# A change to a kernel

A Trainium2 kernel in raw Bass. Each change is traced through the code before it is run; then its result is given, and at the end why.

## The inputs

From the reference program:

~~~python
D_MODEL = 1024
BATCH = 1
SEQ = 512
DEPTH = 1
N_Q_HEADS = 8
N_KV_HEADS = 2
GROUP = N_Q_HEADS // N_KV_HEADS
HEAD_DIM = 64
ROT_DIM = HEAD_DIM // 4
ROPE_THETA = 500000.0
WINDOW = 128
ATTN_BLOCK = 128
ATTN_WIDTH = N_Q_HEADS * HEAD_DIM
KV_WIDTH = N_KV_HEADS * HEAD_DIM
HGRN_HEADS = 4
HGRN_KEY_DIM = 128
HGRN_VAL_DIM = 128
HGRN_KEY_WIDTH = HGRN_HEADS * HGRN_KEY_DIM
HGRN_WIDTH = HGRN_HEADS * HGRN_VAL_DIM
HGRN_CHUNK = 64
IN_SIZES = (ATTN_WIDTH, KV_WIDTH, KV_WIDTH,
            HGRN_KEY_WIDTH, HGRN_KEY_WIDTH, HGRN_WIDTH, HGRN_WIDTH,
            D_MODEL, D_MODEL)
IN_WIDTH = sum(IN_SIZES)
N_GROUPS = 4
EXPERTS_PER_GROUP = 8
N_EXPERTS = N_GROUPS * EXPERTS_PER_GROUP
TOP_K = 2
EXPERT_FF = 512
MOE_BLOCK = 128
NORM_EPS = 1e-6
CHUNK = 64
N_LEFT_CHUNKS = 8
BAND = (N_LEFT_CHUNKS + 1) * CHUNK
D_MIX = D_MODEL
D_ATTN = D_MIX // 2
N_HEADS = D_ATTN // HEAD_DIM
D_POOL = D_MIX - D_ATTN
POOL_WINDOWS = (2, 4, 8, 16)
N_POOL_GROUPS = len(POOL_WINDOWS)
def setup_inputs(seed=0):
    out = dict(first_inputs(seed))
    for name, value in second_inputs(seed + 1).items():
        if name != "x":
            out[name + "_2"] = value
    return out
def setup_inputs(seed=0):
    import zlib
    import numpy as np
    out = dict(_drawn_inputs(seed))
    spreads = {}
    factors = {'q_norm_w': 4.597,
     'k_norm_w': 7.335,
     'attn_sinks': 63.709,
     'hgrn_norm_w': 2.784,
     'b_router_group': 3.224,
     'q_norm_2': 7.971,
     'k_norm_2': 7.968}
    for name, (base, spread) in spreads.items():
        noise = np.random.default_rng([zlib.crc32(name.encode()), seed]).standard_normal(out[name].shape)
        drawn = base * np.exp(spread * noise) if base else spread * noise
        out[name] = __import__('jax').numpy.asarray(drawn.astype(out[name].dtype))
    for name, factor in factors.items():
        out[name] = (out[name] * factor).astype(out[name].dtype)
    return out
~~~

## The kernel

This version passes the check below. Parts that the changes do not touch are left out, as marked.

~~~python
from contextlib import ExitStack
import concourse.bass as bass
from concourse import mybir
ALU = mybir.AluOpType
ACT = mybir.ActivationFunctionType
AX = mybir.AxisListType
F32 = mybir.dt.float32
F32R = mybir.dt.float32r
I32 = mybir.dt.int32
U32 = mybir.dt.uint32
T, D, NB = 512, 1024, 4
EPS = 1e-6
# ... lines 13 to 29 left out
    def __init__(self, sem, by=1):
        self.sem, self.by, self.n, self.at, self.known = sem, by, 0, {}, False
# ... lines 32 to 35 left out
        self.at[key] = self.n
# ... lines 37 to 42 left out
    def wait_ge(self, sig, key):
        v = sig.value(key)
        if self.past.get(id(sig), 0) < v:
            self.past[id(sig)] = v
            self.e.wait_ge(sig.sem, v)
# ... lines 48 to 56 left out
        self.at = 0
        self.lo, self.hi = 0, 8
    def span(self, lo, hi):
        self.lo, self.hi, self.at = lo, hi, lo
    def take(self, n=1):
        for _ in range(16):
# ... lines 63 to 68 left out
        self.at = b + n if b + n < self.hi else self.lo
# ... lines 70 to 83 left out
class Feed:
    def __init__(self, steps, units, first, ahead):
        self.steps, self.units, self.first, self.nh = steps, units, first, ahead
        self.split = self.taken = 0
        self.spread, self.rounded = False, False
    def split_hi(self):
        self.steps.append(("hi", self.first + self.split))
        self.rounded = True
# ... lines 92 to 94 left out
        self.rounded = False
    def split_to(self, j):
        while self.split < min(j, len(self.units)):
            self.split_hi()
            self.split_lo()
# ... lines 100 to 138 left out
    for half in range(2):
# ... lines 140 to 172 left out
        for _ in range(n):
# ... lines 174 to 179 left out
def dense_steps(S, feed, key, nu, nbk, order=None):
# ... lines 181 to 189 left out
def dense(*a):
    for _ in dense_steps(*a):
        pass
def staged(S, feed, key, order, ahead):
    for ui, i in order:
        for step in ahead.get((ui, i), ()):
            S.append(step)
            if step[0] == "split":
                S.pop()
                feed.split_to(feed.taken + step[1])
        assert feed.units[feed.taken + ui].key == key and feed.split > feed.taken + ui
        S.append(("mm", key, ui, i, feed.first + feed.taken + ui))
        if ui == max(q for q, _ in order):
            S.append(("ev", key, i))
    feed.taken += 1 + max(q for q, _ in order)
def norm_steps(name, tb):
# ... lines 206 to 221 stand in the diff
    banks.span(4, 8)
    def attention():
        S.append(("at_square",))
# ... lines 225 to 239 left out
        for it in range(10):
# ... lines 241 to 313 left out
        todo = [(h, lv) for h in range(4) for lv in range(8)]
# ... lines 315 to 345 left out
    feed.spread = True
    interleave(main, chain(attention(), hgrn()))
    feed.spread = False
# ... lines 349 to 366 left out
        at = S.index(("ev", ("wo", 0), i)) + 1
# ... lines 368 to 377 left out
        at = S.index(("ev", ("wo", 1), i)) + 1
# ... lines 379 to 404 left out
        for tb in blocks:
# ... lines 406 to 435 left out
    for step in norm_steps("ffn1", 0):
        S.append(step)
    feed.split_lo()
    S.extend(turn_steps("ffn1", 0, 4))
    S.append(("mm", ("ffn1", "g", 0, 0), 0, 0, feed.first))
    feed.split_to(2)
    S.extend(norm_steps("ffn1", 1))
    S.append(("mm", ("ffn1", "g", 0, 0), 1, 0, feed.first + 1))
    S.append(("ev", ("ffn1", "g", 0, 0), 0))
    S.extend(turn_steps("ffn1", 1, 6))
def with_opening(tail, opening):
# ... lines 447 to 449 left out
    hi, half, normed, lo = opening[:4]
# ... lines 451 to 459 left out
def first_gate_ffn(S, feed, pre, order):
    key = (pre, "g", 0, 0)
    a, b, c, d = order
    rest = [(0, c), (0, d), (1, c), (1, d)]
# ... lines 464 to 476 left out
        feed.taken = 2
    else:
        staged(S, feed, key, [(0, a), (0, b), (1, a), (1, b)] + rest,
               {(0, b): turn_steps(pre, c, 4), (1, a): turn_steps(pre, d, 6), (1, c): [("split", 3)]})
# ... lines 481 to 483 left out
    for half in range(2):
# ... lines 485 to 504 left out
        last[(2, 2)] = turn_steps(name, 1, 6) + [("split", 4)]
# ... lines 506 to 508 left out
def schedule_mixer2(S, feed, p4, first4, next_feed):
# ... lines 510 to 512 left out
           {(0, 0): [("split", 2)], (0, 1): turn_steps("n2", 2, 4), (1, 0): turn_steps("n2", 3, 6), (0, 2): [("m2_bias",)],
            (1, 2): [("split", 3)]})
    banks.span(4, 8)
    main = [dense_steps(S, feed, ("in2", c), 2, 4) for c in (1, 3, 2)]
    feed.spread = True
# ... lines 518 to 521 left out
                    S.extend({(0, 0): [("turn_rows", "ffn2", 3, 4)], (0, 1): norm_steps("ffn2", 1), (1, 0): [("turn_rows", "ffn2", 2, 6)],
                              (1, 1): [("half", "ffn2", 0)]}.get((c, half), []))
# ... lines 524 to 527 left out
    def turn(w):
        for j in range(4):
            b = banks.take()
            S.append(("m2_T", w, j, b))
            banks.give(b)
    def turned(n):
# ... lines 534 to 611 left out
        S.extend(norm_steps("ffn2", 3))
# ... lines 613 to 615 left out
        S.extend(norm_steps("ffn2", 2))
# ... lines 617 to 621 left out
def program(nc, I, out):
# ... lines 623 to 625 left out
    KB = 1024
    ring = base
    arena = base + 64 * KB
    def at(name, off, shape, dt=F32):
        n = 4
        for s in shape[1:]:
            n *= s
        o = arena + int(off * KB)
        assert o % 32 == 0 and o + n <= end, (name, off, n, end - arena)
        return nc.alloc_sbuf_tensor_at(name, shape, dt, offset=o)
    with ctx:
        sigs = []
        def sig(name, by=1):
            s = Sig(ctx.enter_context(nc.semaphore(name)), by)
            sigs.append(s)
            return s
        PS = ctx.enter_context(nc.psum_tensor("PS", [128, 8, 512], F32))
        raw = [nc.alloc_sbuf_tensor_at(f"raw{i}", [128, 2048], F32, offset=ring + i * 8 * KB) for i in range(4)]
        hi = [nc.alloc_sbuf_tensor_at(f"hi{i}", [128, 2048], F32R, offset=ring + (4 + i) * 8 * KB) for i in range(2)]
        lo = [nc.alloc_sbuf_tensor_at(f"lo{i}", [128, 2048], F32R, offset=ring + (6 + i) * 8 * KB) for i in range(2)]
# ... lines 646 to 652 left out
        x_sb = at("x_sb", 0, [128, NB, D])
        C1 = at("C1", 16, [128, NC1])
        SM = at("SM", 19.25, [128, 184])
        def cst(n):
            o, w = CW[n]
            return C1[:, o:o + w]
# ... lines 659 to 665 stand in the diff
        bfar = SM[:, 60:68]
        lbs = SM[:, 68:92]
        ss4, ms4, sd4, rs4 = (SM[:, 92 + 4 * i:96 + 4 * i] for i in range(4))
        gw = SM[:, 108:116]
        ws = SM[:, 140:148]
        hnw, hom = SM[:, 160:161], SM[:, 176:180]
        sh4, n2p = SM[:, 148:152], SM[:, 152:160]
        ssa, msa, warm = SM[:, 164:168], SM[:, 168:172], SM[:, 172:173]
# ... lines 674 to 678 left out
        xs1 = at("xs", 64, [128, NB, D])
        xTh, xTl = at("xTh", 32, [128, 8, T], F32R), at("xTl", 48, [128, 8, T], F32R)
# ... lines 681 to 689 left out
        sq = at("sq", 116, [128, 2, 640])
# ... lines 691 to 743 left out
        gm, gtop, m1, top1, m2, top2, gsum, e2, den = (rt(4) for _ in range(9))
        g1h, dlg = (rt(16).rearrange("p (b n) -> p b n", b=4) for _ in range(2))
        lsel, o1, l2, o2 = (rt(32).rearrange("p (b j) -> p b j", b=4) for _ in range(4))
        ls, *OO = (rt(128).rearrange("p (b g j) -> p b g j", b=4, g=4) for _ in range(3))
        Of = [o.rearrange("p b g j -> p b (g j)") for o in OO]
        cnt, mxn, stp, pf = rt(32), rt(1), rt(8), rt(1)
        gwv = gw.rearrange("p (b k) -> p b k", k=2)
# ... lines 751 to 757 stand in the diff
        xs2 = at("xs2", 32, [128, NB, D])
        xh2, xl2 = at("xh2", 48, [128, 8, T], F32R), at("xl2", 64, [128, 8, T], F32R)
        qn, kn, v2 = (at(n, 80 + 8 * i, [128, NB, 512]) for i, n in enumerate(("qn2", "kn2", "v2")))
# ... lines 761 to 766 left out
        qkw = SM[:, 173:175]
# ... lines 768 to 770 left out
        pTh, pTl = at("pTh", 48, [128, 4, T], F32R), at("pTl", 56, [128, 4, T], F32R)
        a2h, a2l = at("a2h", 64, [128, 4, T], F32R), at("a2l", 72, [128, 4, T], F32R)
# ... lines 773 to 784 stand in the diff
        p_mm, a_ev, v_ev = sig("p_product"), sig("a_evicted"), sig("v_evicted")
        p_at, a_at, v_at = sig("p_attn"), sig("a_attn"), sig("v_attn")
        p_hg, a_hg, v_hg, g_hg = sig("p_hgrn"), sig("a_hgrn"), sig("v_hgrn"), sig("g_hgrn")
        p_rt, a_rt, v_rt, g_rt = sig("p_route"), sig("a_route"), sig("v_route"), sig("g_route")
        p_m2, a_m2, v_m2, g_m2 = sig("p_mix2"), sig("a_mix2"), sig("v_mix2"), sig("g_mix2")
        class Moe:
            def __init__(self, n, loop):
                self.loop = loop
                self.w = [sig(f"{n}d_w{i}", 16) for i in range(12)] if loop else d_w
# ... lines 794 to 808 left out
        for group, first, n in ((p1, 0, len(p1)), (p2, first_moe, len(p2)), (p3, first3, len(p3)), (p5, first5, len(p5))):
# ... lines 810 to 845 left out
        before, experts, experts_again, after = [], [], [], []
# ... lines 847 to 853 left out
        schedule_ffn(after, feed3, "ffn1", (0, 1, 2, 3), "n2")
        schedule_mixer2(after, feed3, p4, first4, feed5)
        schedule_ffn(after, feed5, "ffn2", (3, 2, 1, 0), "final")
        n = next(j for j, q in enumerate(experts) if q[:3] == ("gu", "g", NP - 3))
        experts, experts_tail = experts[:n], experts[n:]
# ... lines 859 to 865 stand in the diff
            "final": ([ot[:, tb, :] for tb in range(NB)], None, None, (0, 1, 2, 3)),
        }
        def x_ready(port, name, tb, c):
            if name == "n1":
                port.wait_ge(d_x[tb], 0)
            elif name == "ffn1":
                port.wait_ge(main.v, ("x", NP - 1, tb, c))
            elif name == "ffn2":
                port.wait_ge(v_m2, ("x", tb, c))
            else:
                port.wait_ge(v_ev, (("ffn1" if name == "n2" else "ffn2", "d", 1, c), tb))
        def normed_rows(port, name, tb, k):
            if tb is None:
                tb = NORMS[name][3][3]
            port.wait_ge(a_norm, (name, "h", tb, k // 4))
            port.wait_ge(v_norm, (name, "l", tb, k // 4))
        def operand(key):
            n = key[0]
            if n in ("ba", "bh"):
                xh, xl = (aTh, aTl) if n == "ba" else (hTh, hTl)
                def ready(port, k, i):
                    port.wait_ge(a_hg, ("aT" if n == "ba" else "hTh", k))
                    port.wait_ge(v_hg, ("aTl" if n == "ba" else "hTl", k))
                return xh, xl, False, ready
            if n == "wo":
                def ready(port, k, i):
                    port.wait_ge(v_ev, ("mT", k))
                return mTh, mTl, True, ready
            if n == "in2":
                return xh2, xl2, key[1] != 3, lambda port, k, i: normed_rows(port, "n2", i if key[1] == 0 else None, k)
            if n in ("ffn1", "ffn2"):
                if key[1] == "d":
                    def ready(port, k, i):
                        if key[2] == 0 and k < 4:
                            port.wait_ge(v_ev, ("hT", n, NORMS[n][3][3]))
                        else:
                            port.wait_ge(v_ev, ("h", n, key[2], k))
# ... lines 903 to 912 stand in the diff
                if f * 128 < FCUTS[g][1]:
                    return h, f
            return None
        by_scalar = ("kv", "fh", "ih") + ZS
# ... lines 917 to 932 stand in the diff
            e.dma_start(POS[:, :], I["positions"]).then_inc(*d_const(3))
            e.dma_start(WQK[:, :, :].rearrange("p h d -> p (h d)"),
                        I["qk_norm"].partition_broadcast(128)[:, 0, :]).then_inc(*d_const(4))
            e.dma_start(hnw, I["hgrn_norm_w"].rearrange("o v -> v o")).then_inc(*d_const(5))
            for u in range(3, first3):
                for s, k in U[u].raw_free:
                    sp.wait_ge(s, k)
                load(u, d_w)
# ... lines 941 to 945 left out
            sp.wait_ge(v_ev, ("h", "ffn2", 1, 10))
            e.dma_start(FNB[:, :], I["final_norm_2"].partition_broadcast(128)[:, 0, :]).then_inc(*d_late(0))
            for tb in range(NB):
                for c in range(2):
                    sp.wait_ge(v_norm, ("final", "x", tb, c))
                    e.dma_start(out[0, tb * 128:tb * 128 + 128, c * 512:c * 512 + 512],
                                ot[:, tb, c * 512:c * 512 + 512]).then_inc(*d_out((tb, c)))
            sp.wait_ge(d_out, (NB - 1, 1))
# ... lines 954 to 963 left out
        def pool_program(pool):
# ... lines 965 to 975 left out
            def r_load():
                pool.wait_ge(v_hg, ("hTl", 3))
                e.dma_start(n2p[:, :], I["norm2_w"].rearrange("o (p k) -> p (o k)", k=8)).then_inc(*d_r(0))
                e.dma_start(WR[:, :, :], I["w_router"]).then_inc(*d_r(1))
# ... lines 980 to 1013 left out
        def pe_moe(pe, m, freed, todo):
            e = pe.e
            def taken(b):
                for s, k in freed.get(b, ()):
                    pe.wait_ge(s, k)
# ... lines 1019 to 1077 left out
            def back(i, tb, c, b):
# ... lines 1079 to 1084 left out
                freed[b] = [(m.v, ("x", i, tb, c))]
            todo.update({"cols": cols, "slots": slots_, "gu": gu, "turn_h": turn_h, "down": down, "combine": back, "back": back})
        def pe_program(pe):
            e = pe.e
            freed = {}
# ... lines 1090 to 1110 stand in the diff
                                        ident)
                    x.then_inc(*p_norm((name, tb, h)))
                    freed[b + h] = [(v_norm, (name, "l", tb, h))]
            def turn_hidden(n, i, b):
                pe.wait_ge(v_ev, ((n, "u", 0, 0), i))
                taken(b)
                for j in range(4):
                    x = e.transpose(PS[:, b, j * 128:j * 128 + 128], sg4[i][:, j * 128:j * 128 + 128], ident)
                x.then_inc(*p_norm(("hT", n, i)))
                freed[b] = [(v_ev, ("hT", n, i))]
# ... lines 1121 to 1128 stand in the diff
                o = PS[:, i, 0:q.n if still else 512]
                k0 = 4 * ui
                final = u + 1 == len(U) or U[u + 1].key != key
                for kk in range(q.kc):
# ... lines 1133 to 1138 stand in the diff
                        e.matmul(o, xh[:, k, c], l[:, kk, :], start=False, stop=False)
                        x = e.matmul(o, xl[:, k, c], h[:, kk, :], start=False, stop=s1)
                    else:
                        e.matmul(o, h[:, kk, c], xh[:, k, :], start=s0, stop=False)
                        e.matmul(o, h[:, kk, c], xl[:, k, :], start=False, stop=False)
                        x = e.matmul(o, l[:, kk, c], xh[:, k, :], start=False, stop=s1)
                x.then_inc(*p_mm((key, ui, i)))
            def ev(key, i):
                scalar = key[0] in by_scalar or (key[0] in ("ffn1", "ffn2") and key[1] == "g") or (key[0] == "in2" and key[1] != 0)
                freed[i] = [(a_ev if scalar else v_ev, (key, i))]
            def at_qT(j, b):
# ... lines 1150 to 1156 left out
            def at_kT(j, b):
# ... lines 1158 to 1163 left out
            def at_scores(it, b):
# ... lines 1165 to 1177 left out
            def at_turn(it, kb, b):
# ... lines 1179 to 1264 left out
            def route():
# ... lines 1266 to 1274 left out
                for q in range(NB):
                    x = e.matmul(PS[:, 2, 0:32], OU[:, 0:128], M[:, q, :], start=q == 0, stop=q == 3)
# ... lines 1277 to 1287 stand in the diff
                        todo[name](*a)
            pe_steps(before + experts)
            yield pe_steps, freed
            def m2_T(w, j, b):
                src = (qn, kn)[w]
                taken(b)
                for i in range(NB):
                    pe.wait_ge(v_m2, ("n1", w, i))
# ... lines 1296 to 1364 left out
        def act_moe(act, m, todo):
# ... lines 1366 to 1382 left out
            def down(i, b):
# ... lines 1384 to 1387 left out
                for h in range(2):
                    e.activation(YH[:, h, :], PS[:, b + h, :], ACT.Copy, scale=ws[:, i % 8:i % 8 + 1]).then_inc(*m.a(("YH", i, h)))
            todo.update({"cols": cols, "hidden": hidden, "turn_h": turn_h, "down": down})
        def act_program(act):
            e = act.e
            def rounded(u, part=None):
# ... lines 1394 to 1396 left out
                act.wait_ge(d_w[q.slot], u)
                for s, k in q.hl_free:
                    act.wait_ge(s, k)
                e.copy(q.hi[:, a:b], q.raw[:, a:b]).then_inc(*a_hi((u, 0) if part == 0 else u))
            def half(name, tb):
                x_ready(act, name, tb, 0)
                e.activation(NORMS[name][0][tb][:, 0:512], x_sb[:, tb, 0:512], ACT.Square,
                             accum_out=ssa[:, tb:tb + 1]).then_inc(*a_norm((name, "sqa", tb)))
            def normed(name, tb):
                c = slice(tb, tb + 1)
                x_ready(act, name, tb, 1)
                e.activation(NORMS[name][0][tb][:, 512:1024], x_sb[:, tb, 512:1024], ACT.Square,
                             accum_out=ss4[:, c]).then_inc(*a_norm((name, "sq", tb)))
                act.wait_ge(v_norm, (name, "ms", tb))
                e.activation(sd4[:, c], ms4[:, c], ACT.Sqrt).then_inc(*a_norm((name, "sd", tb)))
            def turned(name, tb, b):
                th = NORMS[name][1]
                for h in range(2):
                    act.wait_ge(p_norm, (name, tb, h))
                    if name == "ffn2":
                        act.wait_ge(p_m2, ("wo2", 0, 1, 1))
                    e.copy(th[:, 4 * h:4 * h + 4, tb * 128:tb * 128 + 128],
                           PS[:, b + h, :].rearrange("p (k t) -> p k t", k=4)).then_inc(*a_norm((name, "h", tb, h)))
            def turn_hidden(n, i, b):
                act.wait_ge(p_norm, ("hT", n, i))
                e.copy(fth[:, 0:4, i * 128:i * 128 + 128],
                       PS[:, b, :].rearrange("p (k t) -> p k t", k=4)).then_inc(*a_ev(("hT", n, i)))
            def table():
                e.activation(warm, ones[:, 0:1], ACT.Sqrt).then_inc(*a_norm("table"))
# ... lines 1426 to 1440 stand in the diff
                act.wait_ge(v_at, "cos")
                e.activation(COS[:, :, :], CS[:, :, :], ACT.Sin).then_inc(*a_at("cos"))
            def bounds():
# ... lines 1444 to 1448 left out
            def ev(key, i):
# ... lines 1450 to 1457 left out
                elif n == "qh":
                    e.activation(qh[:, i, :], o, ACT.Tanh, scale=0.5).then_inc(*a_ev(done))
                elif n == "fh":
                    e.activation(bb[:, i, :], o, ACT.Tanh, scale=0.5).then_inc(*a_ev(done))
                elif n == "ih":
                    e.copy(vh[:, i, :], o).then_inc(*a_ev(done))
                elif n == "gh":
                    act.wait_ge(a_at, "cos")
                    e.activation(gs[:, i, :], o, ACT.Tanh, scale=0.5).then_inc(*a_ev(done))
# ... lines 1467 to 1474 left out
                elif n == "bh":
                    c = key[1]
                    act.wait_ge(v_ev, ("m", c, i))
                    e.activation(mTh[:, 4 * c + i, :], zr[c][2 * i], ACT.Copy, scale=0.5).then_inc(*a_ev(("mT", 4 * c + i)))
# ... lines 1479 to 1498 left out
            def at_square():
# ... lines 1500 to 1507 left out
            def at_qT(j, b):
                act.wait_ge(p_at, ("qT", j))
                e.copy(qT[:, j, :], PS[:, b, :]).then_inc(*a_at(("qT", j)))
            def at_kT(j, b):
                act.wait_ge(p_at, ("kT", j))
                e.copy(kT[:, j, :], PS[:, b, :]).then_inc(*a_at(("kT", j)))
            def at_scores(it, b):
# ... lines 1515 to 1518 left out
                for q in range(4):
                    e.activation(s[:, q, :], s[:, q, :], ACT.Exp, bias=c[:, 12 + q:13 + q],
                                 accum_out=c[:, 8 + q:9 + q]).then_inc(*a_at(("exp", it, q)))
                e.activation(c[:, 4:8], c[:, 4:8], ACT.Exp).then_inc(*a_at(("es", it)))
            def at_turn(it, kb, b):
# ... lines 1524 to 1550 left out
            def hg_tail1(h):
# ... lines 1552 to 1558 left out
                e.activation(TK[:, :], TK[:, :], ACT.Exp, scale=-1.0).then_inc(*a_hg(("TK", h)))
# ... lines 1560 to 1570 left out
            def hg_out(h, bo):
                act.wait_ge(v_hg, ("ho", h))
                act.wait_ge(p_hg, ("KT", h))
                e.activation(TK[:, :], ho[:, h, :, :].rearrange("p c v -> p (c v)"), ACT.Square).then_inc(*a_hg(("sq", h)))
            def hg_var(a, b):
# ... lines 1576 to 1579 left out
                e.activation(hs, hs, ACT.Exp, scale=-0.5).then_inc(*a_hg(("he", a)))
            def hg_turn(h, b):
                act.wait_ge(p_hg, ("hT", h))
                e.activation(hTh[:, h, :], PS[:, b, :], ACT.Copy, scale=hnw).then_inc(*a_hg(("hTh", h)))
            def hn_half(tb):
                act.wait_ge(v_ev, (("wo", 0), tb))
                e.activation(sqd[:, tb, :], x_sb[:, tb, 0:512], ACT.Square, accum_out=sh4[:, tb:tb + 1]).then_inc(*a_norm(("hn", "half", tb)))
            def norm_hn(tb):
                act.wait_ge(v_ev, (("wo", 1), tb))
                e.activation(sqd[:, 4 + tb, :], x_sb[:, tb, 512:1024], ACT.Square, accum_out=ss4[:, tb:tb + 1]).then_inc(*a_norm(("hn", "sq", tb)))
                act.wait_ge(v_norm, ("hn", "ms", tb))
                e.activation(sd4[:, tb:tb + 1], ms4[:, tb:tb + 1], ACT.Sqrt).then_inc(*a_norm(("hn", "sd", tb)))
# ... lines 1592 to 1595 left out
            def hn_high(tb):
                act.wait_ge(v_norm, ("hn", "rs", tb))
                e.activation(hnh[:, tb, :].rearrange("t (k p) -> t k p", k=8), x_sb[:, tb, :].rearrange("t (p k) -> t k p", k=8),
                             ACT.Copy, scale=rs4[:, tb:tb + 1]).then_inc(*a_rt(("hnh", tb)))
            def route():
                act.wait_ge(v_rt, "dlg")
# ... lines 1602 to 1614 stand in the diff
                        todo[name](*a)
            act_steps(before + experts)
            yield act_steps, {}
            def m2_norm(w):
                src, qs = (qn, kn)[w], QS2[:, 32 * w:32 * w + 32]
                for i in range(NB):
# ... lines 1621 to 1623 left out
                    e.activation(s2[0][:, i, :], src[:, i, :], ACT.Square).then_inc(*a_m2(("sq", w, i)))
                act.wait_ge(v_m2, ("ms", w))
                e.activation(qs, qs, ACT.Sqrt).then_inc(*a_m2(("sd", w)))
            def m2_T(w, j, b):
                act.wait_ge(p_m2, ("T", w, j))
                act.wait_ge(d_b, "pool")
                e.activation((q2T, k2T)[w][:, j, :], PS[:, b, :], ACT.Copy, scale=qkw[:, w:w + 1]).then_inc(*a_m2(("T", w, j)))
            def m2_scores(n):
# ... lines 1632 to 1635 left out
                for q in range(4):
                    e.activation(s[:, q, :], s[:, q, :], ACT.Exp, bias=c[:, 4 + q:5 + q],
                                 accum_out=c[:, 8 + q:9 + q]).then_inc(*a_m2(("exp", n, q)))
# ... lines 1639 to 1649 left out
            def m2_pooled(gi, b):
                act.wait_ge(p_m2, ("pool", gi))
                act.wait_ge(p_mm, (("in2", 2), 1, 3))
                e.activation(pTh[:, gi, :], PS[:, b, :], ACT.Copy, scale=psc[:, gi:gi + 1]).then_inc(*a_m2(("pTh", gi)))
# ... lines 1654 to 1715 left out
        def dve_program(dve):
            e = dve.e
            def rest(u, part=None):
# ... lines 1719 to 1722 left out
                dve.wait_ge(a_hi, key)
                e.tensor_tensor(q.lo[:, a:b], q.raw[:, a:b], q.hi[:, a:b].bitcast(F32), ALU.subtract).then_inc(*v_lo(key))
            def half(name, tb):
                dve.wait_ge(a_norm, (name, "sqa", tb))
                e.tensor_scalar(msa[:, tb:tb + 1], ssa[:, tb:tb + 1], 1.0 / D, EPS, ALU.mult, ALU.add).then_inc(*v_norm((name, "msa", tb)))
            def normed(name, tb):
                c = slice(tb, tb + 1)
                dve.wait_ge(a_norm, (name, "sq", tb))
                dve.wait_ge(v_norm, (name, "msa", tb))
                e.scalar_tensor_tensor(out=ms4[:, c], in0=ss4[:, c], scalar=1.0 / D, in1=msa[:, c], op0=ALU.mult,
                                       op1=ALU.add).then_inc(*v_norm((name, "ms", tb)))
                dve.wait_ge(a_norm, (name, "sd", tb))
                e.reciprocal(rs4[:, c], sd4[:, c]).then_inc(*v_norm((name, "rs", tb)))
                dve.wait_ge(v_norm, (name, "rs", tb))
                if name == "final":
                    dve.wait_ge(d_late, 0)
                    for h in range(2):
                        f = slice(h * 512, h * 512 + 512)
                        e.scalar_tensor_tensor(out=ot[:, tb, f], in0=x_sb[:, tb, f], scalar=rs4[:, c], in1=FNB[:, f], op0=ALU.mult,
                                               op1=ALU.mult).then_inc(*v_norm((name, "x", tb, h)))
                    return
                dve.wait_ge(d_row[name], 0)
                e.scalar_tensor_tensor(out=NORMS[name][0][tb], in0=x_sb[:, tb, :], scalar=rs4[:, c], in1=rows[name][:, :], op0=ALU.mult,
                                       op1=ALU.mult).then_inc(*v_norm((name, "x", tb)))
            def turned(name, tb, b):
                _, th, tl, _ = NORMS[name]
                k, t = (slice(0, 4), slice(4, 8)), slice(tb * 128, tb * 128 + 128)
                for h in range(2):
                    dve.wait_ge(a_norm, (name, "h", tb, h))
                    e.tensor_tensor(tl[:, k[h], t], PS[:, b + h, :].rearrange("p (k t) -> p k t", k=4), th[:, k[h], t].bitcast(F32),
                                    ALU.subtract).then_inc(*v_norm((name, "l", tb, h)))
            def turn_hidden(n, i, b):
                t = slice(i * 128, i * 128 + 128)
                dve.wait_ge(a_ev, ("hT", n, i))
                e.tensor_tensor(ftl[:, 0:4, t], PS[:, b, :].rearrange("p (k t) -> p k t", k=4), fth[:, 0:4, t].bitcast(F32),
                                ALU.subtract).then_inc(*v_ev(("hT", n, i)))
            def norm(name, tb):
                c = slice(tb, tb + 1)
                dve.wait_ge(a_norm, (name, "sq", tb))
                e.tensor_scalar(ms4[:, c], ss4[:, c], 1.0 / D, EPS, ALU.mult, ALU.add).then_inc(*v_norm((name, "ms", tb)))
# ... lines 1763 to 1775 stand in the diff
                dve.wait_ge(v_at, "pf")
                e.tensor_tensor(ANG[:, :, :], bc(PF[:, :], 2, [128, 4, 8]), bc(cst("invf"), 1, [128, 4, 8]),
# ... lines 1778 to 1794 left out
                dve.wait_ge(v_at, "over")
                e.tensor_tensor(CS[:, :, :], CS[:, :, :], KF[:, :, :], ALU.add).then_inc(*v_at("cs2"))
# ... lines 1797 to 1802 stand in the diff
                e.tensor_tensor(le1, l1, lm, ALU.subtract).then_inc(*v_at("le1"))
                dve.wait_ge(a_at, "le0")
# ... lines 1805 to 1814 left out
                dve.wait_ge(d_const, 5)
                e.tensor_scalar(hnw, hnw, 0.5, None, ALU.mult).then_inc(*v_at("hnw"))
            def ev(key, i):
# ... lines 1818 to 1833 left out
                elif n == "bh":
# ... lines 1835 to 1843 left out
                    e.scalar_tensor_tensor(out=mTl[:, 4 * c + i, :], in0=z0, scalar=0.5, in1=mTh[:, 4 * c + i, :].bitcast(F32),
                                           op0=ALU.mult, op1=ALU.subtract).then_inc(*v_ev(("mT", 4 * c + i)))
# ... lines 1846 to 1868 left out
            def at_square():
# ... lines 1870 to 1882 left out
                e.tensor_tensor(qkn[:, i, :, :], qkn[:, i, :, :], WQK[:, :, :], ALU.mult).then_inc(*v_at(("n2", i)))
# ... lines 1884 to 1898 left out
            def at_scores(it, b):
# ... lines 1900 to 1955 left out
            def hg_scaled(h, lv):
                hw = 64 >> lv
                ev_ = E[(7 * h + lv) % 4][:, :].rearrange("p (n w) -> p n w", w=2 * hw)
                kv = kh[:, h, :].rearrange("p (n w) -> p n w", w=2 * hw)
# ... lines 1960 to 2067 left out
                e.tensor_tensor(eq, eq, bc(dec, 1, full), ALU.mult).then_inc(*v_rt((n, "order")))
# ... lines 2069 to 2072 left out
            def route():
# ... lines 2074 to 2102 left out
                e.tensor_tensor(dlg, lg, bc(gm, 2, [128, 4, 4]), ALU.subtract).then_inc(*v_rt("dlg"))
# ... lines 2104 to 2107 left out
                e.tensor_tensor(e2, m2, m1, ALU.subtract).then_inc(*v_rt("e2"))
# ... lines 2109 to 2122 left out
                e.tensor_copy(PI[:, 0:1], pf).then_inc(*v_rt("P"))
                for k in range(2):
# ... lines 2125 to 2138 stand in the diff
                        todo[name](*a)
            dve_steps(before + experts)
            yield dve_steps, {}
            def m2_norm(w):
                src, qs = (qn, kn)[w], QS2[:, 32 * w:32 * w + 32]
                for i in range(NB):
                    dve.wait_ge(a_m2, ("sq", w, i))
# ... lines 2146 to 2152 left out
                for i in range(NB):
                    v = src[:, i, :].rearrange("p (h d) -> p h d", h=8)
                    e.tensor_tensor(v, v, bc(qs[:, 8 * i:8 * i + 8], 2, [128, 8, 64]), ALU.mult).then_inc(*v_m2(("n1", w, i)))
            def m2_pool(gi):
# ... lines 2157 to 2178 left out
                e.scalar_tensor_tensor(out=dd[gi][:, 16:T], in0=cur[:, 32:16 + T], scalar=1.0 / (2 << gi), in1=up[:, gi, 32:16 + T],
                                       op0=ALU.mult, op1=ALU.subtract).then_inc(*v_m2(("mean", gi)))
                dve.wait_ge(v_m2, ("edge", gi))
                e.tensor_tensor(dd[gi][:, 0:16], dd[gi][:, 0:16], up[:, gi, 16:32], ALU.subtract).then_inc(*v_m2(("dd", gi)))
# ... lines 2183 to 2244 left out
        for _, whole, over in engines:
# ... lines 2246 to 2266 left out
        def run(e, name, whole, over):
            port = Port(e)
# ... lines 2269 to 2291 left out
        def _(e):
            run(e, *engines[0])
        @blk.scalar
        def _(e):
            run(e, *engines[1])
        @blk.vector
        def _(e):
            run(e, *engines[2])
        @blk.gpsimd
        def _(e):
            run(e, *engines[3])
        @blk.tensor
        def _(e):
            run(e, *engines[4])
def constants():
# ... lines 2307 to 2328 left out
    for lv in range(7):
        h = 64 >> lv
# ... lines 2331 to 2337 stand in the diff
    import numpy as np
    import concourse.bacc as bacc
    from concourse.bass_utils import run_bass_kernel_spmd as run
    arrays = {n: np.ascontiguousarray(inputs[n]) for n in NAMES}
# ... lines 2342 to 2347 left out
    def rows(a):
# ... lines 2349 to 2363 left out
    I = {n: nc.dram_tensor("in_" + n, a.shape, mybir.dt.from_np(a.dtype), kind="ExternalInput").ap()
# ... lines 2365 to 2369 left out
~~~

## The check

Each version is built for the chip and then run in the instruction-level simulator with its race detector on. The run must end, and the outputs must be finite and agree with the reference within bounds. A version can fail by a data race, a semaphore race, a deadlock, NaN or inf, wrong values, a read of memory that it has not written, or a refusal by the build. The simulator fills memory that was never written with NaN and refuses most reads of bytes that still belong to an earlier tile.

## Change 1, to the kernel above

~~~diff
--- before.py
+++ after.py
@@ -206,16 +206,27 @@
     return [("half", name, tb), ("normed", name, tb)]
 def turn_steps(name, tb, b):
     return [("turn_rows", name, tb, b), ("turned", name, tb, b)]
-def norm_order(S, feed, name, order):
-    for tb in order:
-        S.append(("norm", name, tb))
-    feed.split_to(feed.taken + 1)
-    S.append(("turn", name))
+def first_rows(S, feed):
+    def split(u):
+        S.extend([("hi", u), ("lo", u)])
+        feed.split += 1
+    S.append(("warm",))
+    S.append(("norm", "n1", 0))
+    S.extend([("hi", 0, 0), ("lo", 0, 0)])
+    S.extend(turn_steps("n1", 0, 4))
+    S.extend([("hi", 0, 1), ("lo", 0, 1)])
+    feed.split = 1
+    S.append(("norm", "n1", 1))
+    split(1)
+    S.extend(turn_steps("n1", 1, 6))
+    n2, n3 = ("norm", "n1", 2), ("norm", "n1", 3)
+    staged(S, feed, ("qa",), [(0, 0), (1, 0), (0, 1), (1, 1), (0, 2), (1, 2), (0, 3), (1, 3)],
+           {(1, 0): [n2], (0, 1): [n3], (1, 1): turn_steps("n1", 2, 4), (0, 2): turn_steps("n1", 3, 6), (1, 2): [("split", 3)],
+            (0, 3): [("split", 4)]})
 def schedule_mixer1(S, p1):
     feed = Feed(S, p1, 0, 2)
     banks = Banks()
-    norm_order(S, feed, "n1", (0, 1, 2, 3))
-    dense(S, feed, ("qa",), 2, 4)
+    first_rows(S, feed)
     S.append(("rope",))
     S.append(("bounds",))
     dense(S, feed, ("kv",), 2, 4)
@@ -659,7 +670,7 @@
         def bc(a, axis, shape):
             return a.unsqueeze(axis).broadcast_to(shape)
         ident, ones = cst("ident"), cst("ones")
-        n1c, n2c, f1c, mxc, f2c = (SM[:, 8 * i:8 * i + 8] for i in range(5))
+        n2c = SM[:, 8:16]
         psc = SM[:, 40:44]
         lbr = SM[:, 44:52]
         sink = SM[:, 52:60]
@@ -751,7 +762,7 @@
         FNB = at("FNB", 128, [128, D])
         xs_f1 = at("xs_ffn1", 32, [128, NB, D])
         xs_f2 = [at(f"xs{tb}_ffn2", o, [128, D]) for tb, o in enumerate((104, 88, 84, 80))]
-        rows = {n: at(f"row_{n}", o, [128, D]) for n, o in (("ffn1", 92), ("n2", 28), ("ffn2", 108))}
+        rows = {n: at(f"row_{n}", o, [128, D]) for n, o in (("n1", 88), ("ffn1", 92), ("n2", 28), ("ffn2", 108))}
         fxh, fxl = at("xh_ffn", 48, [128, 8, T], F32R), at("xl_ffn", 64, [128, 8, T], F32R)
         fth, ftl = at("th_ffn", 80, [128, 11, T], F32R), at("tl_ffn", 102, [128, 11, T], F32R)
         sg4 = [at(f"sg{i}_ffn", 124 + 2 * i, [128, 512]) for i in range(4)]
@@ -773,12 +784,12 @@
         W0 = [at(f"PP{i}", 80 + 2.0625 * i, [128, 16 + T]) for i in range(2)]
         dd = [at(f"dd{i}", 84.25 + 2 * i, [128, T]) for i in range(4)]
         ot = at("ot", 32, [128, NB, D])
-        d_first, d_const, d_late, d_out = (sig("d_" + n, 16) for n in ("first", "const", "late", "out"))
+        d_ident, d_first, d_const, d_late, d_out = (sig("d_" + n, 16) for n in ("ident", "first", "const", "late", "out"))
         d_x = [sig(f"d_x{i}", 16) for i in range(NB)]
         d_w = [sig(f"d_w{i}", 16) for i in range(12)]
         d_z = [sig(f"d_z{i}", 16) for i in range(2)]
         d_zr = [sig(f"d_zr{i}", 16) for i in range(2)]
-        d_row = {n: sig("d_row_" + n, 16) for n in ("ffn1", "n2", "ffn2")}
+        d_row = {n: sig("d_row_" + n, 16) for n in ("n1", "ffn1", "n2", "ffn2")}
         d_r, d_b, d_bt = sig("d_router", 16), sig("d_small", 16), sig("d_bias", 16)
         p_norm, a_norm, v_norm = sig("p_turned"), sig("a_norm"), sig("v_norm")
         a_hi, v_lo = sig("a_rounded"), sig("v_rest")
@@ -859,7 +870,7 @@
         experts_tail.insert(1 + next(j for j, q in enumerate(experts_tail) if q[:2] == ("turn_h", NP - 1)), ("table",))
         joint = with_opening(experts_tail, opening)
         NORMS = {
-            "n1": (xs1, n1c, xTh, xTl, (0, 1, 2, 3)),
+            "n1": ([xs1[:, tb, :] for tb in range(NB)], xTh, xTl, (0, 1, 2, 3)),
             "ffn1": ([xs_f1[:, tb, :] for tb in range(NB)], fxh, fxl, (0, 1, 2, 3)),
             "n2": ([xs2[:, tb, :] for tb in range(NB)], xh2, xl2, (0, 1, 2, 3)),
             "ffn2": ([xs_f2[tb][:, :] for tb in range(NB)], fxh, fxl, (3, 2, 1, 0)),
@@ -903,10 +914,7 @@
                     return fth, ftl, True, ready
                 by_rows = key[2:] == (0, 0)
                 return fxh, fxl, by_rows, lambda port, k, i: normed_rows(port, n, i if by_rows else None, k)
-            def ready(port, k, i):
-                port.wait_ge(a_norm, ("n1", "h", k))
-                port.wait_ge(v_norm, ("n1", "l", k))
-            return xTh, xTl, n in ("qa", "kv", "ih", "gh"), ready
+            return xTh, xTl, n in ("qa", "kv", "ih", "gh"), lambda port, k, i: normed_rows(port, "n1", i if n == "qa" else None, k)
         def earlier_gate(half, gi, i):
             for h, g in reversed([(h, g) for h in range(2) for g in range(3) if (h, g) < (half, gi)]):
                 f = FCUTS[g][0] // 128 + i
@@ -917,16 +925,22 @@
         by_both = ("qh", "gh")
         def sp_program(sp):
             e = sp.e
-            e.dma_start(C1[:, 0:128], I["c_f32"][:, 0:128]).then_inc(*d_first(0))
-            e.dma_start(SM[:, 0:68], I["c_par"]).then_inc(*d_first(1))
-            for tb in range(NB):
+            def load_x(tb):
                 e.dma_start(x_sb[:, tb, :], I["x"][0, tb * 128:tb * 128 + 128, :]).then_inc(*d_x[tb](0))
             def load(u, w):
                 q = U[u]
                 dst = q.raw[:, 0:q.kc * q.n].rearrange("p (k n) -> p k n", k=q.kc)
                 e.dma_start(dst, q.src).then_inc(*w[q.slot](u))
-            for u in range(3):
-                load(u, d_w)
+            load_x(0)
+            e.dma_start(rows["n1"][:, :], I["norm1_w"].partition_broadcast(128)[:, 0, :]).then_inc(*d_row["n1"](0))
+            e.dma_start(C1[:, 0:128], I["c_f32"][:, 0:128]).then_inc(*d_ident(0))
+            load(0, d_w)
+            load_x(1)
+            load(1, d_w)
+            for tb in range(2, NB):
+                load_x(tb)
+            e.dma_start(SM[:, 0:68], I["c_par"]).then_inc(*d_first(1))
+            load(2, d_w)
             e.dma_start(C1[:, 128:NC1], I["c_f32"][:, 128:NC1]).then_inc(*d_const(0))
             e.dma_start(M1[:, :], I["c_m1"]).then_inc(*d_const(1))
             e.dma_start(MK[:, :], I["c_mask"]).then_inc(*d_const(2))
@@ -1090,21 +1104,11 @@
             def taken(b):
                 for s, k in freed.get(b, ()):
                     pe.wait_ge(s, k)
-            def turn(name):
-                xs, _, _, _, order = NORMS[name]
-                for tb in order:
-                    for c in range(8):
-                        pe.wait_ge(d_first, 1)
-                        pe.wait_ge(v_norm, (name, "x", tb))
-                        if tb == order[0]:
-                            taken(c)
-                        x = e.transpose(PS[:, c, tb * 128:tb * 128 + 128], xs[:, tb, c * 128:c * 128 + 128], ident)
-                        if tb == order[3]:
-                            x.then_inc(*p_norm((name, c)))
-                            freed[c] = [(v_norm, (name, "l", c))]
             def turn_rows(name, tb, b):
                 for h in range(2):
                     pe.wait_ge(v_norm, (name, "x", tb))
+                    if name == "n1":
+                        pe.wait_ge(d_ident, 0)
                     taken(b + h)
                     for j in range(4):
                         x = e.transpose(PS[:, b + h, j * 128:j * 128 + 128], NORMS[name][0][tb][:, h * 512 + j * 128:h * 512 + j * 128 + 128],
@@ -1121,8 +1125,9 @@
             def mm(key, ui, i, u):
                 q = U[u]
                 xh, xl, still, ready = operand(key)
-                pe.wait_ge(a_hi, u)
-                pe.wait_ge(v_lo, u)
+                first = (u, 0) if u == 0 else u
+                pe.wait_ge(a_hi, first)
+                pe.wait_ge(v_lo, first)
                 if ui == 0:
                     taken(i)
                 h, l = (x[:, 0:q.kc * q.n].rearrange("p (k n) -> p k n", k=q.kc) for x in (q.hi, q.lo))
@@ -1133,6 +1138,9 @@
                     k = k0 + kk
                     s0, s1 = k == 0, final and kk == q.kc - 1
                     ready(pe, k, i)
+                    if kk == 2:
+                        pe.wait_ge(a_hi, u)
+                        pe.wait_ge(v_lo, u)
                     c = slice(i * 128, i * 128 + 128)
                     if still:
                         e.matmul(o, xh[:, k, c], h[:, kk, :], start=s0, stop=False)
@@ -1277,11 +1285,11 @@
                 x.then_inc(*p_rt("count"))
                 freed[1] = [(v_rt, "rkm")]
                 freed[2] = [(v_rt, "count")]
-            todo = {"turn": turn, "mm": mm, "ev": ev, "at_qT": at_qT, "at_kT": at_kT, "at_scores": at_scores, "at_turn": at_turn,
+            todo = {"turn_rows": turn_rows, "mm": mm, "ev": ev, "at_qT": at_qT, "at_kT": at_kT, "at_scores": at_scores, "at_turn": at_turn,
                     "at_values": at_values, "hg_products": hg_products, "hg_tail3": hg_tail3, "hg_sums": hg_sums, "hg_state": hg_state,
                     "hg_turn": hg_turn, "hn_turn": hn_turn, "logits": logits, "route": route}
             pe_moe(pe, main, freed, todo)
-            todo.update({"turn_rows": turn_rows, "turn_hidden": turn_hidden})
+            todo.update({"turn_hidden": turn_hidden})
             def pe_steps(steps):
                 for name, *a in steps:
                     if name in todo:
@@ -1426,15 +1434,12 @@
             def norm(name, tb):
                 c = slice(tb, tb + 1)
                 x_ready(act, name, tb, 0)
-                e.activation(xs1[:, tb, :], x_sb[:, tb, :], ACT.Square, accum_out=ss4[:, c]).then_inc(*a_norm((name, "sq", tb)))
+                e.activation(NORMS[name][0][tb], x_sb[:, tb, :], ACT.Square, accum_out=ss4[:, c]).then_inc(*a_norm((name, "sq", tb)))
                 act.wait_ge(v_norm, (name, "ms", tb))
                 e.activation(sd4[:, c], ms4[:, c], ACT.Sqrt).then_inc(*a_norm((name, "sd", tb)))
-            def turn(name):
-                _, wcol, th, _, _ = NORMS[name]
-                for c in range(8):
-                    act.wait_ge(d_first, 1)
-                    act.wait_ge(p_norm, (name, c))
-                    e.activation(th[:, c, :], PS[:, c, :], ACT.Copy, scale=wcol[:, c:c + 1]).then_inc(*a_norm((name, "h", c)))
+            def warm_up():
+                act.wait_ge(v_norm, "warm")
+                e.activation(warm, warm, ACT.Sqrt).then_inc(*a_norm("warm"))
             def rope():
                 act.wait_ge(v_at, "sin")
                 e.activation(SIN[:, :, :], SN[:, :, :], ACT.Sin).then_inc(*a_at("sin"))
@@ -1602,13 +1607,13 @@
                 e.activation(dlg, dlg, ACT.Exp).then_inc(*a_rt("dlg"))
                 act.wait_ge(v_rt, "e2")
                 e.activation(e2, e2, ACT.Exp).then_inc(*a_rt("e2"))
-            todo = {"norm": norm, "turn": turn, "rope": rope, "bounds": bounds, "ev": ev, "at_square": at_square, "at_qT": at_qT,
+            todo = {"warm": warm_up, "norm": norm, "turned": turned, "rope": rope, "bounds": bounds, "ev": ev, "at_square": at_square, "at_qT": at_qT,
                     "at_kT": at_kT, "at_scores": at_scores, "at_turn": at_turn, "at_values": at_values,
                     "hg_log": hg_log, "hg_k": hg_k, "z_sig": z_sig, "hg_decay": hg_decay, "hg_tail1": hg_tail1, "at_high": at_high,
                     "hg_tail3": hg_tail3, "hg_out": hg_out, "hg_var": hg_var, "hg_turn": hg_turn, "hn": norm_hn,
                     "hn_turn": hn_turn, "hn_half": hn_half, "hnh": hn_high, "route": route}
             act_moe(act, main, todo)
-            todo.update({"hi": rounded, "half": half, "normed": normed, "turned": turned, "table": table})
+            todo.update({"hi": rounded, "half": half, "normed": normed, "table": table})
             def act_steps(steps):
                 for name, *a in steps:
                     if name in todo:
@@ -1763,13 +1768,11 @@
                 dve.wait_ge(a_norm, (name, "sd", tb))
                 e.reciprocal(rs4[:, c], sd4[:, c]).then_inc(*v_norm((name, "rs", tb)))
                 dve.wait_ge(v_norm, (name, "rs", tb))
-                e.tensor_scalar(xs1[:, tb, :], x_sb[:, tb, :], rs4[:, tb:tb + 1], None, ALU.mult).then_inc(*v_norm((name, "x", tb)))
-            def turn(name):
-                _, wcol, th, tl, _ = NORMS[name]
-                for c in range(8):
-                    dve.wait_ge(a_norm, (name, "h", c))
-                    e.scalar_tensor_tensor(out=tl[:, c, :], in0=PS[:, c, :], scalar=wcol[:, c:c + 1], in1=th[:, c, :].bitcast(F32),
-                                           op0=ALU.mult, op1=ALU.subtract).then_inc(*v_norm((name, "l", c)))
+                dve.wait_ge(d_row[name], 0)
+                e.scalar_tensor_tensor(out=NORMS[name][0][tb], in0=x_sb[:, tb, :], scalar=rs4[:, tb:tb + 1], in1=rows[name][:, :],
+                                       op0=ALU.mult, op1=ALU.mult).then_inc(*v_norm((name, "x", tb)))
+            def warm_up():
+                e.memset(warm, 1.0).then_inc(*v_norm("warm"))
             def rope():
                 dve.wait_ge(d_const, 5)
                 e.tensor_copy(PF[:, :], POS[:, :]).then_inc(*v_at("pf"))
@@ -1797,6 +1800,7 @@
                 dve.wait_ge(v_at, "cs2")
                 e.tensor_scalar(CS[:, :, :], CS[:, :, :], 3.1415925, -3.1415925, ALU.min, ALU.max).then_inc(*v_at("cos"))
             def bounds():
+                dve.wait_ge(d_first, 1)
                 e.tensor_tensor(lm, l0, l1, ALU.max).then_inc(*v_at("lm"))
                 dve.wait_ge(v_at, "lm")
                 e.tensor_tensor(le0, l0, lm, ALU.subtract).then_inc(*v_at("le0"))
@@ -2125,14 +2129,14 @@
                     e.tensor_tensor(Of[k], Of[k], bc(gwv[:, :, k], 2, [128, 4, 32]), ALU.mult).then_inc(*v_rt(("Ow", k)))
                 dve.wait_ge(v_rt, ("Ow", 1))
                 e.tensor_tensor(we, Of[0], Of[1], ALU.add).then_inc(*v_rt("we"))
-            todo = {"norm": norm, "turn": turn, "rope": rope, "bounds": bounds, "ev": ev, "at_square": at_square,
+            todo = {"warm": warm_up, "norm": norm, "turned": turned, "rope": rope, "bounds": bounds, "ev": ev, "at_square": at_square,
                     "at_norm": at_norm, "at_rope": at_rope, "at_scores": at_scores, "at_weights": at_weights, "hg_zero": hg_zero,
                     "hg_f": hg_f, "hg_scan": hg_scan, "hg_decay": hg_decay, "hg_scaled": hg_scaled, "hg_place": hg_place,
                     "hg_tail1": hg_tail1, "hg_tail2": hg_tail2, "at_low": at_low, "hg_state": hg_state, "hg_out": hg_out, "hg_sum": hg_sum, "hg_var": hg_var,
                     "hg_scale": hg_scale, "hg_turn": hg_turn, "hn": norm_hn, "hn_turn": hn_turn, "logits": logits, "route": route,
                     "hnl": hn_rest, "ones": make_ones}
             pick_block = dve_moe(dve, main, todo)
-            todo.update({"lo": rest, "half": half, "normed": normed, "turned": turned})
+            todo.update({"lo": rest, "half": half, "normed": normed})
             def dve_steps(steps):
                 for name, *a in steps:
                     if name in todo:
@@ -2331,7 +2335,7 @@
         mk[:, lv, :] = (s // (2 * h) == t // (2 * h)) & (s // h % 2 == 0) & (t // h % 2 == 1)
     mk[:, 7, :] = s == t
     return c, m1, mk.reshape(128, NMASK)
-NAMES = ["x", "w_in", "hgrn_norm_w", "w_branch_attn", "w_branch_hgrn", "w_out", "norm2_w", "w_gate_experts",
+NAMES = ["x", "norm1_w", "w_in", "hgrn_norm_w", "w_branch_attn", "w_branch_hgrn", "w_out", "norm2_w", "w_gate_experts",
          "w_up_experts", "w_down_experts", "ffn1_w_gate_2", "ffn1_w_up_2", "ffn1_w_down_2", "w_in_2", "q_norm_2", "k_norm_2",
          "pool_w_2", "w_out_2", "ffn2_w_gate_2", "ffn2_w_up_2", "ffn2_w_down_2", "final_norm_2", "ffn1_norm_2", "mix_norm_2", "ffn2_norm_2"]
 def kernel(**inputs):
~~~

### Trace

1. Hunks in order.
 - `norm_order` is replaced by `first_rows`, and `schedule_mixer1` calls it in place of the first `dense`.
 - Of the SM columns only `n2c` keeps a name.
 - `rows["n1"]` appears at arena offset 88, 4 KiB long.
 - Semaphores `d_ident` and `d_row["n1"]` are added.
 - The n1 entry of `NORMS` becomes a 4-tuple with a list of row slices.
 - `operand` uses `normed_rows` for n1.
 - SP reorders its loads.
 - PE loses `turn`, and `turn_rows` gains a `d_ident` wait. `mm` waits on half of unit 0, then on the whole at `kk == 2`.
 - ACT and DVE lose `turn` and gain `warm_up`. The DVE norm multiplies by the row. `bounds` waits on `d_first`.
 - `NAMES` gains `norm1_w`.

2. Schedule by hand. The steps run: warm, norm 0, hi/lo (0,0), turn 0 in banks 4 and 5, hi/lo (0,1), norm 1, hi/lo 1, turn 1 in banks 6 and 7. Then come mm(0,0), norm 2, mm(1,0), ev 0, norm 3, mm(0,1), turn 2 (4,5), mm(1,1), ev 1, turn 3 (6,7), mm(0,2), split 3, mm(1,2), ev 2, split 4, mm(0,3), mm(1,3), ev 3. `feed.split` is 2 at the first assert, and `feed.split > feed.taken + ui` reads 2 > 1, so it holds. `feed.taken` ends at 2 and split at 4.

3. Can split 3 block? Unit 2 reuses a `hi` buffer, of which there are two, so its rounding has to wait for unit 0's last product, mm(0,3), which stands after it in the list. ACT stops at hi 2 and DVE at lo 2. What mm(1,2) and mm(0,3) need is `normed_rows` for rows 2 and 3 and units 0 and 1. ACT `turned` 3 and DVE `turned` 3 both precede the split. Bank 3 is untouched before, so `taken(3)` is empty. PE therefore reaches mm(0,3) without ACT. Split 4 waits for mm(1,3), which needs nothing later. No cycle forms. The `hl_free` construction is in left-out lines; unit 0's last product is still i=3.

4. Can the opening block? PE turn 0 waits `(name, "x", 0)`. DVE issues that from norm 0, which needs ACT's sq and sd; ACT has already passed its warm step, fed by the DVE memset. ACT then does hi(0,0) before `turned` 0, and DVE does lo(0,0) before `turned` 0. Neither half needs PE. Later, ev 0 on DVE waits mm(1,0), which needs unit 1 and rows 0, all earlier. ACT norm 3 waits for ms 3, after ev 0 on DVE. Up to norm 3 the chain runs backwards through the list.

5. Half of unit 0. `rounded` posts `a_hi((u, 0) if part == 0 else u)`, so part 1 posts key 0. PE waits `(u, 0)` for kk 0 and 1, then `a_hi, u` and `v_lo, u` at `kk == 2`. Is half of a 4x512 unit exactly kk 0 and 1? With 2048 columns the half is 1024, the end of kk 1. The slice computation itself is left out. Other units wait on the whole key before the first product.

6. PSUM. Turn 2 writes bank 4: `freed[b + h] = [(v_norm, (name, "l", tb, h))]` makes PE wait for DVE's subtract, which itself waits for ACT's copy of that bank. Turn 3 on 6 and 7 is the same with rows 1. Products stay in banks 0 to 3, and ev reads bank i only after the final unit. ACT and DVE never read one bank together, since `dve.wait_ge(a_norm, (name, "h", tb, h))` separates them. Attention later takes banks 4 to 7 through the same `freed` entries.

7. Operand order. `qa` waits for its own row block i and k//4. Every other n1 key passes None, giving `NORMS[name][3][3]` = 3. One counter per engine runs over rows 0 to 3, so the count for (3,0) covers all halves of rows 0 to 2. Row half h holds k 4h to 4h+3, and `turn_rows` takes columns `h * 512 + j * 128`, the same chunk k as the removed `c * 128`. The values agree: the weight now multiplies along the row before the transpose instead of per partition after it.

8. Loads. The DVE norm has `dve.wait_ge(d_row[name], 0)` before reading the row. `x_sb` is covered by ACT's `d_x[tb]` wait through sd. `ident` is covered by `pe.wait_ge(d_ident, 0)`, and later transposes follow on PE. `d_first` now has one increment, so key 1 is worth 16, matched by one DMA. Each new semaphore has one DMA in flight, so no count is filled by another transfer.

9. The removed `turn` carried `act.wait_ge(d_first, 1)`. Who now orders the reads of SM 0:68? DVE has `dve.wait_ge(d_first, 1)` at the head of `bounds`, before lm. ACT's exponent in `bounds` produces the le0 that DVE awaits and has to follow DVE's le0. Sink, bfar and psc are read in attention and later, after `bounds`, so they inherit the order. A left-out wait on `d_first` key 0 cannot be judged.

10. `warm` is SM column 172, outside the 0:68 DMA. DVE memsets it, and ACT waits `v_norm, "warm"` before the in-place Sqrt of 1.0, so nothing unwritten is read. `table` rewrites it much later on ACT.

11. Memory of the row: arena 88 to 92 KiB. The printed neighbours at that time are xTh 32 to 48, xTl 48 to 64, xs 64 to 80 and sq at 116. Does anything write 88 to 92, or xs rows 2 and 3, before norm 3 and turn 3? New exposure: DVE ev 0 now precedes norm 3 and turn 2. The qa destination and the homes of `M1`, `MK`, `WQK` and `POS` are in left-out lines. Writers of that space that follow kv products are ordered, because PE's (.,3) products waited for DVE's low rows 3. The printed lines show no clash.

12. Legality. `scalar_tensor_tensor` takes two SBUF tensors starting at partition 0 and a [128,1] scalar. The n1 slices are [128,1024], like the row. The row DMA has the form of the final norm load, and `norm1_w` is now in `NAMES`. The Trainium skill's VectorE page warns about same-engine read-after-write; the new read of rs4 has its explicit wait, `dve.wait_ge(v_norm, (name, "rs", tb))`.

13. Weighing. Nothing printed leads to a fault. The riskiest new access is the DVE read of `rows["n1"]` at offset 88 in norm 3, after ev 0. Its data is closed by the `d_row` wait, while its placement rests on unprinted allocations. An overlap there would show as a data race or a refused read. The forecast is a pass.

Verdict before the run: it passes the check (chance of passing: 77 in 100).

### Result

The version passed the check. It also gave the right result on a Trainium2 chip.

## Why change 1 passed

A near version failed with a semaphore race:

~~~text
SemaphoreRace: PE (I-5917) waits for semaphore $100 d_first >= 16, which can be met by SP (I-217) (incremented it to 16) and also by SP (I-223) (incremented it to 32): on hardware the wait may pass after either.
~~~

From that version to this one:

~~~diff
--- before.py
+++ after.py
@@ -785,5 +785,5 @@
         dd = [at(f"dd{i}", 84.25 + 2 * i, [128, T]) for i in range(4)]
         ot = at("ot", 32, [128, NB, D])
-        d_first, d_const, d_late, d_out = (sig("d_" + n, 16) for n in ("first", "const", "late", "out"))
+        d_ident, d_first, d_const, d_late, d_out = (sig("d_" + n, 16) for n in ("ident", "first", "const", "late", "out"))
         d_x = [sig(f"d_x{i}", 16) for i in range(NB)]
         d_w = [sig(f"d_w{i}", 16) for i in range(12)]
@@ -934,5 +934,5 @@
             load_x(0)
             e.dma_start(rows["n1"][:, :], I["norm1_w"].partition_broadcast(128)[:, 0, :]).then_inc(*d_row["n1"](0))
-            e.dma_start(C1[:, 0:128], I["c_f32"][:, 0:128]).then_inc(*d_first(0))
+            e.dma_start(C1[:, 0:128], I["c_f32"][:, 0:128]).then_inc(*d_ident(0))
             load(0, d_w)
             load_x(1)
@@ -1109,5 +1109,5 @@
                     pe.wait_ge(v_norm, (name, "x", tb))
                     if name == "n1":
-                        pe.wait_ge(d_first, 0)
+                        pe.wait_ge(d_ident, 0)
                     taken(b + h)
                     for j in range(4):
@@ -1801,4 +1801,5 @@
                 e.tensor_scalar(CS[:, :, :], CS[:, :, :], 3.1415925, -3.1415925, ALU.min, ALU.max).then_inc(*v_at("cos"))
             def bounds():
+                dve.wait_ge(d_first, 1)
                 e.tensor_tensor(lm, l0, l1, ALU.max).then_inc(*v_at("lm"))
                 dve.wait_ge(v_at, "lm")
~~~

The easiest break is the early identity wait. The old kernel also put the C1 and SM loads on `d_first`, but its printed waits, in `turn`, all used `d_first, 1`, worth 32, the total of both DMAs, so neither could stand in for the other. The change lets PE transpose n1 rows once only the identity has landed, so PE now needs the first load alone.

The near version did that with `pe.wait_ge(d_first, 0)`, worth 16, while the SM load also incremented `d_first`. The message says the wait for 16 can be met by the SP increment to 16 and also by the one to 32. These are likely the C1 and SM loads, since those are the two printed increments of `d_first`. The message gives the ambiguity, and the Trainium skill's page "DMA: Bandwidth & Descriptors" gives the chip's rule: two DMAs in flight on one semaphore can fill each other's count, so `ident` could be read stale. The near version on a chip: not run.

Here `.then_inc(*d_ident(0))` and `pe.wait_ge(d_ident, 0)` give the load its own semaphore, with one increment. `d_first` keeps only the SM load, and `dve.wait_ge(d_first, 1)` orders the parameter reads in `bounds`. Half of unit 0 is covered by the waits at `kk == 2`.

The trace in hindsight. The forecast was right. Step 8 decided it: "Each new semaphore has one DMA in flight", with `d_first` key 1 worth 16, recounts correctly. Step 2 is false in "is 2 at the first assert ... reads 2 > 1": the first assert has `ui` 0 and reads 2 > 0; 2 > 1 belongs to mm(1,0). Step 1 is false in "only `n2c` keeps a name": `psc`, `lbr` and `sink` keep theirs; four of the five removed-line names go. Steps 3, 5, 9 and 11 rested partly on left-out lines: `hl_free`, the half slice, the body of `bounds`, and what else occupies arena 88 to 92. The pass shows no fault in the simulated run from these, the placement of `rows["n1"]` included.

To carry over. When a wait is moved earlier so that it needs only the first of several DMAs on one semaphore, check whether a later DMA on that semaphore is ordered after the wait or after the increments that the wait counts; if it is ordered after neither, the wait needs such an order, a semaphore of its own or the full total.
